# A change to a kernel

A Trainium2 kernel in raw Bass. Each change is traced through the code before it is run; then its result is given, and at the end why.

## The inputs

From the reference program:

~~~python
D_MODEL = 1024
BATCH = 1
SEQ = 1024
DEPTH = 1
DEC_BATCH = 8
DEC_SEQ = 4
PAST_LEN = 256
PAGE_SIZE = 128
HEAD_DIM = 64
W_FOX = D_MODEL // 4
W_NSA = D_MODEL // 4
W_HG = D_MODEL // 2
H_FOX = W_FOX // HEAD_DIM
H_NSA = W_NSA // HEAD_DIM
DK_HG = 128
DV_HG = 128
H_HG = W_HG // DV_HG
N_NSA_BRANCH_KV = 6
P_IN = 3 * W_FOX + H_FOX + W_NSA + N_NSA_BRANCH_KV * HEAD_DIM + 3 * H_NSA + 2 * H_HG * DK_HG + 2 * W_HG
Q_BLOCK = 128
FOX_FGATE_BIAS = 4.0
CMP_LEN = 32
CMP_STRIDE = 16
CMP_HIDDEN = 128
SLC_LEN = 64
SLC_TOPN = 16
N_LOCAL_FORCED = 2
WINDOW = 512
N_BUCKETS = 32
MAX_DIST = 128
HG_CHUNK = 64
N_EXPERTS = 16
N_GROUPS = 4
E_PER_GROUP = N_EXPERTS // N_GROUPS
TOPK = 2
D_EXPERT = 256
ALPHA = (2 * DEPTH) ** 0.25
BETA = (8 * DEPTH) ** -0.25
EPS = 1e-5
NEG = -1e30
BIG = 1e30
TINY = 1e-30
F32 = jnp.float32
kernel_name = 'hybrid_fox_nsa_hgrn2_grouped_moe_step'
~~~

The reference program's inputs, by name, type and shape:

~~~text
x_prompt: float32 [1, 1024, 1024]
x_sample: float32 [8, 4, 1024]
cache_fox_kv: float32 [1, 20, 128, 2, 4, 64]
cache_fox_logf: float32 [1, 20, 128, 4]
cache_nsa_kv: float32 [1, 20, 128, 4, 64]
state_nsa_win: float32 [1, 8, 256, 2, 64]
state_hgrn: float32 [1, 8, 4, 128, 128]
page_table: int32 [8, 2]
ln_in_g: float32 [1024]
ln_in_b: float32 [1024]
w_in: float32 [1, 1024, 3472]
b_in: float32 [1, 3472]
hg_lb_logits: float32 [1, 512]
hg_norm_g: float32 [1, 128]
nsa_cmp_w1: float32 [1, 2, 32, 64, 128]
nsa_cmp_w2: float32 [1, 2, 128, 64]
nsa_cmp_pe: float32 [1, 2, 32, 64]
rel_bias_table: float32 [32, 4]
w_out: float32 [1, 1024, 1024]
ln1_g: float32 [1, 1024]
ln1_b: float32 [1, 1024]
router_w: float32 [1024, 16]
router_bias: float32 [16]
exp_w1: float32 [1, 16, 1024, 256]
exp_w3: float32 [1, 16, 1024, 256]
exp_w2: float32 [1, 16, 256, 1024]
ln2_g: float32 [1, 1024]
ln2_b: float32 [1, 1024]
~~~

## The kernel

This version passes the check below. Parts that the changes do not touch are left out, as marked.

~~~python
import math
from contextlib import ExitStack
import numpy as np
import concourse.bass as bass
from concourse import mybir
F32 = mybir.dt.float32
I32 = mybir.dt.int32
ALU = mybir.AluOpType
ACT = mybir.ActivationFunctionType
AXX = mybir.AxisListType.X
P = 128
D = 1024
NC = D // P
SEQ = 1024
DB, DS = 8, 4
NS = DB * DS
NTOK = SEQ + NS
NT = 9
PAST, PAGE = 256, 128
NP = PAST // PAGE
H, HD = 4, 64
WIN, NCMP, NCMPS = 512, 63, 15
NE, FE = 16, 256
TILES = NE + (2 * NTOK - NE) // P
# ... lines 25 to 27 left out
MASKED = -1e30
FLOOR = -1e29
TINY = 1e-30
# ... lines 31 to 33 left out
FQ, FK, FV, FF, NQ, NKV, NG, HQ, HF, HI, HG = 0, 256, 512, 768, 772, 1028, 1412, 1424, 1936, 2448, 2960
P_IN = 3472
SLCW, WINW = 1151, 767
STRIPW = SLCW + WINW
SK = PAST + NS
SKC = SK + NCMPS
def rows(t):
# ... lines 41 to 43 left out
CONST = {}
def shape_constants():
    parts, at = [], 0
    def put(name, a):
        nonlocal at
        full = np.zeros((P, a.shape[1]), np.float32)
        full[:a.shape[0]] = a
        CONST[name] = (at, a.shape[1])
        parts.append(full)
        at += a.shape[1]
    i = np.arange(P)
    put("ident", np.eye(P))
# ... lines 56 to 62 stand in the diff
    oh = np.zeros((P, SKC))
    for c in range(SKC):
        for q in range(DS):
# ... lines 66 to 83 left out
    put("steps", np.tile(np.arange(NT) * float(P), (P, 1)))
    put("tiles", np.tile(np.arange(TILES) * 1.0, (P, 1)))
    put("token", (np.arange(NT)[None, :] * P + i[:, None] < NTOK))
    put("iota16", np.tile(np.arange(16) - 99.0, (P, 1)))
# ... lines 88 to 106 left out
        self.sems, self.count, self.at = {}, {}, {}
# ... lines 108 to 118 left out
class Engine:
    def __init__(self, ev, e, name):
        self.ev, self.e, self.name, self.jobs = ev, e, name, {}
    def stage(self, name):
        self.key = f"{name}_by_{self.name}"
    def at(self, event):
        key, n = self.ev.known[event] if self.ev.known else ("counting", 1)
        return self.ev.sem(key), n
    def own(self):
        return self.ev.sem(self.last), self.ev.count[self.last]
    def done(self, *events):
        self.last = self.key
        return self.ev.add(self.key, 1, events)
# ... lines 132 to 142 stand in the diff
        return self.at(("filled", ring, self.jobs.get(ring, -1) + 1))
    def job(self, ring):
        return self.bank(ring)
    def drained(self, ring, *events):
        return self.done(("drained", ring, self.jobs[ring]), *events)
# ... lines 148 to 151 left out
def program(nc, ctx, I, O_, known):
# ... lines 153 to 158 stand in the diff
        def __init__(self, at):
            self.at = at
        def take(self, n, *shape, dt=F32):
            a = arena[:, self.at:self.at + n]
            self.at += n
            assert self.at <= 53200, self.at
            if dt is not F32:
                a = a.bitcast(dt)
            if len(shape) == 1:
                a = a.rearrange("p (a b) -> p a b", a=shape[0])
            if len(shape) == 2:
                a = a.rearrange("p (a b c) -> p a b c", a=shape[0], b=shape[1])
            return a
    def skew(base, offset, *dims):
        return bass.AP(base.tensor, base.offset + offset, [list(base.ap[0])] + [list(d) for d in dims])
    z = Zone(0)
    consts = z.take(CW)
    C = {n: consts[:, a:a + w] for n, (a, w) in CONST.items()}
    ident, ones = C["ident"], C["ones"]
    ln_g, ln_b = z.take(D), z.take(D)
    eps_col = z.take(1)
    stats, mv, rstd = z.take(NT * 12, NT), z.take(NT * 2, NT), z.take(NT)
# ... lines 181 to 191 stand in the diff
    w2d = z.take(2 * P)
    X1 = Zone(body).take(NT * D, NT)
    tail = 53200 - 2 * 4096 - NC * NTOK
    z = Zone(tail)
# ... lines 196 to 199 left out
    hk, hb, hs, qe, ke = (z.take(NTOK) for _ in range(5))
    HZ, HQs, HY = ([z.take(NTOK) for _ in range(2)] for _ in range(3))
    lev = [z.take(NTOK) for _ in range(2)]
    AT, ATs, Sall, KeT = z.take(SEQ, 8), z.take(NS), z.take(9 * P, 9), z.take(9 * P, 9)
# ... lines 204 to 225 stand in the diff
    tabX, pt_sb = early.take(H), early.take(16, dt=I32)
    assert early.at <= top
# ... lines 228 to 240 left out
    Wo = Zone(z.at).take(NC * D, NC)
# ... lines 242 to 260 left out
    for h in range(H):
        w_blocks.append([(0, HQ + h * P, P), (P, HF + h * P, P), (2 * P, HG + h * P, P)])
    w_blocks.append([x for h in range(H) for x in ((h * P, FQ + h * HD, HD), (h * P + HD, NQ + h * HD, HD))])
# ... lines 264 to 277 stand in the diff
            ("x0_loaded", "x1_loaded", "w0_loaded", "w1_loaded", "w2_loaded", "w3_loaded", "xt_filled", "xt_by_act", "xt_by_vec", "gu_filled", "exp_done",
             "silu_steps", "hidden_done", "ht_filled", "ht_done", "dn_filled", "y_by_act", "y_by_vec", "y0_stored", "y1_stored")}
    x_rows = nc.dram_tensor("x_rows", (SLOTS, D), F32, kind="Internal").ap()
    y_rows = nc.dram_tensor("y_rows", (SLOTS, D), F32, kind="Internal").ap()
# ... lines 282 to 288 left out
    def expert_of(e, k):
        at = bass.ds(k, 1)
        expert = e.value_load(ek_int[0:1, at], min_val=0, max_val=NE - 1)
        half = e.value_load(par_int[0:1, at], min_val=0, max_val=2)
# ... lines 293 to 296 left out
        for dst, src in ((Wgu[:, bass.ds(half * NC, NC), 0:FE], I["exp_w1"]), (Wgu[:, bass.ds(half * NC, NC), FE:], I["exp_w3"]),
                         (Wd[:, bass.ds(half * 2, 2), :], I["exp_w2"])):
            e.dma_start(dst, src[0, one].rearrange("e (c p) f -> p (e c) f", p=P), cond=fresh).then_inc(msem[f"w{b}_loaded"], 16)
    @block.sync
    def _(e):
        E = Engine(ev, e, "sync")
# ... lines 303 to 324 left out
        for h in range(H):
            load_w(2 + h)
            if h:
                e.wait_ge(*E.at(("hgrn done", h - 1)))
# ... lines 329 to 336 stand in the diff
        e.wait_ge(*E.at(("states stored", H - 1)))
        e.dma_start(tab33[0:32, :], I["rel_bias_table"]).then_inc(*E.moved("tab_in"))
        e.dma_start(tab33[32:33, :], I["masked_row"]).then_inc(*E.moved("tab_in"))
        e.dma_start(onehot[0:33, :], I["bucket_rows"]).then_inc(*E.moved("tab_in"))
        load_w(7)
        for h in range(H):
            e.wait_ge(*E.at(("strip rows", h)))
            e.dma_start(strip_rows[h], strip_tmp).then_inc(*E.moved("strip_out", ("strip stored", h)))
# ... lines 345 to 353 stand in the diff
        e.dma_start(w2[:, :, 0:64], I["nsa_cmp_w2"][0].rearrange("k x d -> x k d")).then_inc(*E.moved("cmp_in"))
        e.dma_start(pe_sb[0:32, :].rearrange("l (k d) -> l k d", k=2), I["nsa_cmp_pe"][0].rearrange("k l d -> l k d")).then_inc(*E.moved("cmp_in"))
        e.dma_start(pt_sb[0:1, :], I["page_table"].rearrange("b j -> (b j)").rearrange("(a n) -> a n", a=1)).then_inc(*E.moved("table_in"))
        for q in range(DS):
# ... lines 358 to 364 left out
        for n in range(DB * NP):
            page = page_of(n)
            bb, jj = n // NP, n % NP
            e.dma_start(Nc[:, bb, jj, :], nkp[bass.ds(page, 1)].rearrange("a p x -> p (a x)")).then_inc(*E.moved("cache_in"))
# ... lines 369 to 376 stand in the diff
        for n in range(DB * NP):
# ... lines 378 to 384 stand in the diff
        e.dma_start(ln_b, bcast(I["ln1_b"][0], D)).then_inc(*E.moved("ln1_in"))
        e.wait_ge(*E.at("projected out"))
        e.dma_start(rw, I["router_w"].rearrange("(c p) n -> p c n", p=P)).then_inc(*E.moved("router_in"))
        e.dma_start(rbias, bcast(I["router_bias"], NE)).then_inc(*E.moved("router_in"))
# ... lines 389 to 419 left out
    def _(e):
        E = Engine(ev, e, "tensor")
        E.banks = banks
        mm = e.matmul
        E.stage("p1")
        e.wait_ge(*E.at("consts_in"))
        for t in range(NT):
            e.wait_ge(*E.at(("x normal", t)))
            r = rows(t)
            for half in range(2):
                ring = "act" if half else "vec"
# ... lines 431 to 462 left out
        for part in PROJECTION:
# ... lines 464 to 567 left out
        bk = E.bank("vec")
# ... lines 569 to 580 left out
        bk = E.bank("vec")
        mm(bk[:, 0:NCMP], w2d[:, 0:P], gx[:, 0:NCMP], start=True, stop=True).then_inc(*E.filled("vec"))
        e.wait_ge(*E.free("vec"))
        bk = E.bank("vec")
        mm(bk[:NCMP, 0:64], gx[:, NCMP:2 * NCMP], w2[:, 1, 0:64], start=True, stop=True).then_inc(*E.filled("vec"))
        def decay_rows(h):
            for g in range(2):
                e.wait_ge(*E.free("vec"))
                bk = E.bank("vec")
                for c in range(4):
# ... lines 591 to 646 stand in the diff
        e.wait_ge(*E.at("cache_in"))
        for b in range(DB):
            e.wait_ge(*E.free("vec"))
            bk = E.bank("vec")
            for c in range(2):
                for j in range(NP):
                    last = e.transpose(bk[:, (2 * c + j) * P:(2 * c + j + 1) * P], Nc[:, b, j, 64 * c:64 * c + P], ident)
            last.then_inc(*E.filled("vec"))
            e.wait_ge(*E.free("vec"))
            bk = E.bank("vec")
# ... lines 657 to 668 stand in the diff
            bk = E.bank("act")
# ... lines 670 to 674 left out
        bk = E.bank("vec")
        for j, src in enumerate((fkv8[:NS, 0:P], fkv8[:NS, P:2 * P], nkvg8[:NS, 64:192], nkvg8[:NS, 256:384])):
# ... lines 677 to 681 left out
        bk = E.bank("vec")
# ... lines 683 to 689 left out
        bk = E.bank("vec")
        mm(bk[:, 0:SKC], TX, C["s_onehot"], start=True, stop=True).then_inc(*E.filled("vec"))
        e.wait_ge(*E.free("vec"))
        bk = E.bank("vec")
# ... lines 694 to 704 left out
        bk = E.bank("vec")
        mm(bk[:, 0:120], w2d[:, 0:P], gx[:, 0:120], start=True, stop=True).then_inc(*E.filled("vec"))
        e.wait_ge(*E.free("vec"))
        bk = E.bank("vec")
# ... lines 709 to 714 left out
        bk = E.bank("vec")
# ... lines 716 to 728 left out
        bk = E.bank("vec")
# ... lines 730 to 745 left out
        bk = E.bank("vec")
# ... lines 747 to 755 left out
        bk = E.bank("vec")
        mm(bk[:64, 0:P], nkvg8[:NS, 192:256], PTs[1][:NS, 2, :], start=True, stop=False)
        mm(bk[:64, 0:P], nkvg8[:NS, 320:384], PTs[2][:NS, 2, :], start=False, stop=False)
        for b in range(DB):
# ... lines 760 to 762 left out
                mm(bk[:64, o], Wc[:, b, j, 64:128], PTs[2][:, j, o], start=False, stop=False)
# ... lines 764 to 770 stand in the diff
        def turn_x1(t):
            e.wait_ge(*E.at(("x1", t)))
            r = rows(t)
            for half in range(2):
                ring = "act" if half else "vec"
# ... lines 776 to 779 left out
                last.then_inc(*E.filled(ring, ("x1 read", t)))
        for t in range(NT):
            r = rows(t)
            for half in range(2):
# ... lines 784 to 791 stand in the diff
                    turn_x1(x)
        for t in GROUPS[-1]:
            turn_x1(t)
        e.wait_ge(*E.at("x1T by act"))
# ... lines 796 to 798 left out
        bk = E.bank("vec")
# ... lines 800 to 806 left out
        bk = E.bank("vec")
# ... lines 808 to 827 left out
        def gate_up(k, b, w4):
            half = e.value_load(par_int[0:1, bass.ds(k, 1)], min_val=0, max_val=2)
# ... lines 830 to 838 left out
        def down(k, b):
            half = e.value_load(par_int[0:1, bass.ds(k, 1)], min_val=0, max_val=2)
# ... lines 841 to 867 left out
    def _(e):
        E = Engine(ev, e, "scalar")
        E.banks = banks
# ... lines 871 to 880 left out
        def transposed(dst, tag, tiles=range(NT)):
# ... lines 882 to 890 left out
        def projected(h, part):
            for m, (a, n) in part:
                dst = (HQs, HZ, HY)[m][h % 2]
# ... lines 894 to 903 left out
        for part in PROJECTION:
# ... lines 905 to 949 left out
        e.wait_ge(*E.at("bcolq ready"))
        for h in range(H):
# ... lines 952 to 959 stand in the diff
            for a in range(0, STRIPW, 512):
# ... lines 961 to 967 stand in the diff
        e.wait_ge(*E.own())
        act(LF, LF, ACT.Exp, scale=-1.0).then_inc(*E.done())
        e.wait_ge(*E.own())
        act(LF, LF, ACT.Ln, bias=1.0).then_inc(*E.done("fox softplus"))
        E.stage("p3")
        for t in range(8):
            e.wait_ge(*E.full("act"))
            bk = E.job("act")
            e.copy(KT[0:64, :, t * P:(t + 1) * P], bk[0:64].rearrange("p (c n) -> p c n", c=4)).then_inc(*E.drained("act", "KT by act"))
        def gelu_exp(n, tag):
            e.wait_ge(*E.at((tag, "inner")))
# ... lines 979 to 1010 stand in the diff
            e.copy(FKT[:, :, b, :], bk.rearrange("p (c n) -> p c n", c=2)).then_inc(*E.drained("act", "sample keys by act"))
        gelu_exp(240, "sample cmp hidden")
# ... lines 1013 to 1019 left out
        act(rs, rs, ACT.Exp, scale=-1.0).then_inc(*E.done("router exp"))
# ... lines 1021 to 1059 left out
    def _(e):
        E = Engine(ev, e, "vector")
        E.banks = banks
        tt, ts, stt, cp = e.tensor_tensor, e.tensor_scalar, e.scalar_tensor_tensor, e.tensor_copy
# ... lines 1064 to 1092 left out
        def transposed(dst, tag, tiles=range(NT)):
# ... lines 1094 to 1118 left out
        for h in range(H):
# ... lines 1120 to 1201 left out
            tt(oTh[:, h, :], oraw, hy, ALU.mult).then_inc(*E.done(("hgrn done", h)))
        E.stage("p2b")
# ... lines 1204 to 1210 stand in the diff
            r = rows(t)
            e.wait_ge(*E.full("vec"))
            bk = E.job("vec")
            dst = fkv[:, t, :] if t < 8 else fkv8[:NS]
            tt(dst, bk[:r], b_fkv[:r], ALU.add).then_inc(*E.drained("vec", ("fkv", t), "fkv ready"))
        e.memset(tmp9, 0.0).then_inc(*E.done())
        for t in range(NT):
# ... lines 1218 to 1220 left out
            dst = nkvg[:, t, :] if t < 8 else nkvg8[:NS]
            tt(dst, bk[:r, 0:400], b_nkvg[:r], ALU.add).then_inc(*E.drained("vec", ("nkvg", t), "nkvg ready"))
        e.wait_ge(*E.own())
        for src, dst in ((nkvg, tmp9[:, 0:8, :]), (nkvg8[:NS].rearrange("p (a n) -> p a n", a=1), tmp9[:NS, 8:9, :])):
            cp(dst[:, :, 0:4], src[:, :, 396:400]).then_inc(*E.done())
            cp(dst[:, :, 4:16], src[:, :, 384:396]).then_inc(*E.done("gate logits"))
        e.wait_ge(*E.own())
        e.wait_ge(*E.at("fox softplus"))
# ... lines 1229 to 1236 stand in the diff
            bk = E.job("vec")
            cp(kcvc[:, t * P:(t + 1) * P], bk[:, 0:P]).then_inc(*E.done())
            cp(KT[64:128, 0:2, t * P:(t + 1) * P], bk[64:128, P:3 * P].rearrange("p (c n) -> p c n", c=2)).then_inc(*E.drained("vec", "KT by vec"))
        e.wait_ge(*E.full("vec"))
        bk = E.job("vec")
# ... lines 1242 to 1266 left out
        bk = E.job("vec")
        cp(KC[64:128, 0:NCMP], bk[64:128, 0:NCMP]).then_inc(*E.drained("vec"))
        e.wait_ge(*E.full("vec"))
        bk = E.job("vec")
        cp(VC[:NCMP, :], bk[:NCMP, 0:64]).then_inc(*E.drained("vec", "KC ready"))
# ... lines 1272 to 1361 stand in the diff
            bk = E.job("vec")
# ... lines 1363 to 1368 left out
        bk = E.job("vec")
# ... lines 1370 to 1386 left out
        tt(TX.rearrange(bhq, b=DB, h=H), skew(tabX, 0, [0, DB], [1, H], [0, DS]),
                C["s_expand"].rearrange(bhq, b=DB, h=H), ALU.mult).then_inc(*E.done("sample operands"))
        e.wait_ge(*E.full("vec"))
        bk = E.job("vec")
        tt(f_bias, bk[:, 0:SK], C["s_mask"][:, 0:SK], ALU.add).then_inc(*E.drained("vec"))
        e.wait_ge(*E.full("vec"))
        bk = E.job("vec")
        tt(s_bias, bk[:, 0:SKC], C["s_mask"], ALU.add).then_inc(*E.drained("vec"))
        e.wait_ge(*E.full("vec"))
        bk = E.job("vec")
# ... lines 1397 to 1406 left out
        bk = E.job("vec")
        cp(KCs[64:128, :], bk[64:128, 0:120]).then_inc(*E.drained("vec"))
        e.wait_ge(*E.full("vec"))
        bk = E.job("vec")
        cp(VCs[:NCMPS], bk[:NCMPS].rearrange("p (b d) -> p b d", b=DB)).then_inc(*E.drained("vec", "sample cmp ready"))
        for k in range(4):
            w = SK if k < 3 else NCMPS
            bias = f_bias if k == 0 else s_bias[:, 0:SK] if k < 3 else s_bias[:, SK:SKC]
# ... lines 1415 to 1420 left out
        for k in range(4):
# ... lines 1422 to 1427 left out
            gate = None if k == 0 else gsel[:, (1, 2, 0)[k - 1]:(1, 2, 0)[k - 1] + 1]
            if k:
                ins = ts(Ss[k][:, 0:w], Ss[k][:, 0:w], ss[:, 4 + k:5 + k], gate, ALU.mult, ALU.mult)
            else:
                ins = ts(Ss[k][:, 0:w], Ss[k][:, 0:w], ss[:, 4 + k:5 + k], None, ALU.mult)
# ... lines 1433 to 1441 left out
        for part in range(2):
            e.wait_ge(*E.full("vec"))
            bk = E.job("vec")
# ... lines 1445 to 1451 stand in the diff
        def add_residual(t):
            r = rows(t)
            e.wait_ge(*E.at(f"xres{t}_in"))
# ... lines 1455 to 1465 left out
        bk = E.job("vec")
# ... lines 1467 to 1478 left out
        first = True
        for a in range(4):
            for b in range(a + 1, 4):
                dst = rg if first else rgm
# ... lines 1483 to 1485 left out
                first = False
# ... lines 1487 to 1515 left out
        bk = E.job("vec")
# ... lines 1517 to 1591 left out
    def _(e):
        E = Engine(ev, e, "gpsimd")
        tt = e.tensor_tensor
# ... lines 1595 to 1627 left out
        for b in range(DB):
            e.dma_start(O_["new_nsa_win_s"][0, b, PAST - DS:].rearrange("t k d -> t (k d)"), nkvg8[DS * b:DS * b + DS, 256:384]).then_inc(*E.moved("kv_out"))
        E.stage("attn")
# ... lines 1631 to 1639 stand in the diff
        e.wait_ge(*E.at(("states stored", H - 1)))
        e.wait_ge(*E.at("zeros stored"))
# ... lines 1642 to 1681 left out
    for _ in range(2):
# ... lines 1683 to 1688 left out
~~~

## The check

Each version is built for the chip and then run in the instruction-level simulator with its race detector on. The run must end, and the outputs must be finite and agree with the reference within bounds. A version can fail by a data race, a semaphore race, a deadlock, NaN or inf, wrong values, a read of memory that it has not written, or a refusal by the build. The simulator fills memory that was never written with NaN and refuses most reads of bytes that still belong to an earlier tile.

## Change 1, to the kernel above

~~~diff
--- before.py
+++ after.py
@@ -56,7 +56,7 @@
     put("ones", np.ones((P, P)))
     put("negtri", -(i[:, None] <= i[None, :]).astype(np.float32))
     put("negones", -np.ones((P, P)))
-    put("diagmask", np.where(i[None, :] > i[:, None], MASKED, 0))
+    put("diagmask", np.where(i[None, :] > i[:, None], -MASKED, 0))
     r_b, r_h, r_q = i // 16, i // 4 % 4, i % 4
     j = np.arange(NS)
     q_of, bk = i // 32, i % 32
@@ -132,11 +132,13 @@
     def moved(self, key, event=None):
         return self.ev.add(key, 16, [event or key])
     def free(self, ring):
-        n = self.jobs.get(ring, -1) + 1
-        return self.at(("drained", ring, n - 4) if n >= 4 else "consts_in")
+        n, depth = self.jobs.get(ring, -1) + 1, len(self.banks[ring])
+        return self.at(("drained", ring, n - depth) if n >= depth else "consts_in")
+    def emptied(self, ring):
+        return self.at(("drained", ring, self.jobs[ring]))
     def bank(self, ring):
         n = self.jobs[ring] = self.jobs.get(ring, -1) + 1
-        return self.banks[ring][n % 4]
+        return self.banks[ring][n % len(self.banks[ring])]
     def filled(self, ring, *events):
         return self.done(("filled", ring, self.jobs[ring]), *events)
     def full(self, ring):
@@ -153,6 +155,7 @@
     ev = Events(nc, ctx, known)
     arena = ctx.enter_context(nc.sbuf_tensor("arena", [P, 53200], F32))
     banks = {r: [ctx.enter_context(nc.psum_tensor(f"{r}{n}", [P, 512], F32))[:, :] for n in range(4)] for r in ("vec", "act")}
+    banks["turned"], banks["summed"] = banks["act"][0:3], banks["act"][3:4]
     x_spill = nc.dram_tensor("x_spill", (P, NT * D), F32, kind="Internal").ap()
     strip_rows = nc.dram_tensor("strip_rows", (H, P, STRIPW), F32, kind="Internal").ap()
     class Zone:
@@ -181,11 +184,11 @@
     LF, GT, tmp9 = z.take(NT * 4, NT), z.take(NT * 12, NT), z.take(NT * 16, NT)
     QTs = z.take(H * NS, H)
     fkv8, nkvg8 = z.take(512), z.take(400)
+    GI = z.take(8 * 16, 8)
     oTh = z.take(4 * NTOK, 4)
     body = z.at
-    top = 53200 - (8 * 512 + 32 * P + 2 * P + P + 2 + 240 + 240 + 64 + 64 + 2 * P)
+    top = 53200 - (32 * P + 2 * P + P + 2 + 240 + 240 + 64 + 64 + 2 * P)
     z = Zone(top)
-    OT = z.take(8 * 512, 8)
     w1c, w2 = z.take(32 * P, 32), z.take(2 * P, 2)
     pe_sb, pc = z.take(P), z.take(2)
     gx, gu, KC, VC = z.take(240), z.take(240), z.take(64), z.take(64)
@@ -204,22 +207,29 @@
     S0, VM, ebl = z.take(DB * P, DB), z.take(DB * P, DB), z.take(16)
     assert z.at <= tail, (z.at, tail)
     z = Zone(body)
-    QT = z.take(H * SEQ, H)
+    QT, oTs = z.take(H * SEQ, H), z.take(H * NS, H)
     fkv, nkvg = z.take(8 * 512, 8), z.take(8 * 400, 8)
-    bcolq, b_fkv, b_nkvg = z.take(H), z.take(512), z.take(400)
-    assert z.at <= tail
-    tab33, tabB = z.take(H), z.take(H * P, H)
+    zp = Zone(z.at)
+    bcolq, b_fkv, b_nkvg = z.take(2 * H, 2), z.take(512), z.take(400)
+    zc = Zone(z.at)
+    tab33, tabB, kcvc = z.take(H), z.take(H * P, H), z.take(NTOK)
+    kept = z.at
     small = z.take(4 * 16, 4)
-    KT, kcvc = z.take(4 * SEQ, 4), z.take(NTOK)
-    strip_s, strip_w, negc, foxdiag = z.take(1024), z.take(640), z.take(1024), z.take(SEQ, 8)
+    KT = z.take(4 * SEQ, 4)
+    strip_s, strip_w = [z.take(1024) for _ in range(2)], [z.take(640) for _ in range(2)]
     zs = Zone(z.at)
-    S = [z.take(1024) for _ in range(4)]
+    cumf, foxdiag = [z.take(1024) for _ in range(2)], [z.take(SEQ, 8) for _ in range(2)]
+    S = [[z.take(1024) for _ in range(2)] for _ in range(2)]
     PT = [z.take(1024, 8) for _ in range(2)]
+    Sw = [[zc.take(640), zc.take(64)] for _ in range(2)]
+    PTw = [zp.take(640, 5), zp.take(P, 1)]
+    assert zc.at <= kept and zp.at <= kept - (H + H * P + NTOK)
     assert z.at <= top, (z.at, top)
     attention_end = z.at
     onehot, strip_tmp = zs.take(STRIPW), zs.take(STRIPW)
+    assert zs.at <= tail
     z = Zone(body)
-    oTa = z.take(4 * NTOK, 4)
+    z.take(4 * NTOK)
     Fc = z.take(DB * NP * 512, DB, NP)
     early = Zone(attention_end)
     Nc, Wc, LFc = early.take(DB * NP * 256, DB, NP), early.take(DB * NP * P, DB, NP), early.take(DB * NP * H, DB, NP)
@@ -264,14 +274,30 @@
     w_blocks.append([(0, FK, 512)])
     w_blocks.append([(0, NKV, 396), (396, FF, 4)])
     w_view = I["w_in"][0].rearrange("(c p) n -> p c n", p=P)
-    UNITS = [(h, kind, i) for h in range(H) for i in range(8) for kind in ("fox", "slc", "win", "cmp")]
+    PAIRS = [(h, i, kinds) for h in range(H) for i in range(8) for kinds in (("fox", "slc"), ("win", "cmp"))]
     def unit_keys(kind, i):
         if kind == "cmp":
             return 0, min(8 * i + 7, NCMP), 1
         first = max(0, i - 4) if kind == "win" else 0
         return first * P, (i + 1 - first) * P, i + 1 - first
-    def transpose_rings(u, nb):
-        return [("act", "vec")[(u + j) % 2] for j in range((nb + 3) // 4)]
+    def score_chunks(i, kinds):
+        return [(j, a, min(512, unit_keys(kind, i)[1] - a)) for a in (0, 512) for j, kind in enumerate(kinds) if a < unit_keys(kind, i)[1]]
+    def bias_pieces(h, i, kind, a, n):
+        first, L, _ = unit_keys(kind, i)
+        if kind == "fox":
+            off = min(n, i * P - a)
+            whole = [(0, off, cumf[h % 2][:, a:a + off])] if off > 0 else []
+            return whole + ([(n - P, P, foxdiag[h % 2][:, i, :])] if a + n == L else [])
+        if kind == "cmp":
+            return [(0, n, skew(strip_s[h % 2], 896 - P * i + 31, [16, n]))]
+        strip, off = (strip_s, 896 - P * i) if kind == "slc" else (strip_w, WIN - P * i)
+        return [(0, n, strip[h % 2][:, off + first + a:off + first + a + n])]
+    def least(i, kind, j):
+        return 3 + 4 * j + sum(len(bias_pieces(0, i, kind, a, n)) for k, a, n in score_chunks(i, (kind,)))
+    def score_tiles(d):
+        return Sw[d // 2 % 2] if d % 2 else S[d // 2 % 2]
+    def turned_tiles(d):
+        return PTw if d % 2 else PT
     xt_bank, ht_bank = (banks["act"][0], banks["vec"][0]), banks["act"][1]
     gu_bank, dn_bank = (banks["vec"][1], banks["vec"][2]), (banks["act"][2], banks["vec"][3])
     msem = {n: ctx.enter_context(nc.semaphore(f"moe_{n}")) for n in
@@ -329,8 +355,8 @@
             e.dma_start(S0, I["state_hgrn"][0, :, h].rearrange("b d v -> d b v")).then_inc(*E.moved("s0_in", ("s0", h)))
         load_w(6)
         e.wait_ge(*E.at(("hgrn done", H - 1)))
-        e.dma_start(bcolq[0:64, :], b[FQ:FQ + 256].rearrange("(h p) -> p h", p=HD), allow_slow_non_contiguous=True).then_inc(*E.moved("attn_in"))
-        e.dma_start(bcolq[64:128, :], b[NQ:NQ + 256].rearrange("(h p) -> p h", p=HD), allow_slow_non_contiguous=True).then_inc(*E.moved("attn_in"))
+        e.dma_start(bcolq[0:64, 0, :], b[FQ:FQ + 256].rearrange("(h p) -> p h", p=HD), allow_slow_non_contiguous=True).then_inc(*E.moved("attn_in"))
+        e.dma_start(bcolq[64:128, 0, :], b[NQ:NQ + 256].rearrange("(h p) -> p h", p=HD), allow_slow_non_contiguous=True).then_inc(*E.moved("attn_in"))
         e.dma_start(b_fkv, bcast(b[FK:FK + 512], 512)).then_inc(*E.moved("attn_in"))
         e.dma_start(b_nkvg[:, 0:396], bcast(b[NKV:NKV + 396], 396)).then_inc(*E.moved("attn_in"))
         e.dma_start(b_nkvg[:, 396:400], bcast(b[FF:FF + 4], 4)).then_inc(*E.moved("attn_in"))
@@ -345,9 +371,10 @@
             e.wait_ge(*E.at(("strip stored", h)))
         def load_strips(h):
             at = strip_rows.offset + h * P * STRIPW
-            e.dma_start(strip_s, bass.AP(strip_rows.tensor, at + 127, [[STRIPW - 1, P], [1, 1024]])).then_inc(*E.moved("strip_in", ("strips", h)))
-            e.dma_start(strip_w, bass.AP(strip_rows.tensor, at + SLCW + 127, [[STRIPW - 1, P], [1, 640]])).then_inc(*E.moved("strip_in", ("strips", h)))
+            e.dma_start(strip_s[h % 2], bass.AP(strip_rows.tensor, at + 127, [[STRIPW - 1, P], [1, 1024]])).then_inc(*E.moved("strip_in", ("strips", h)))
+            e.dma_start(strip_w[h % 2], bass.AP(strip_rows.tensor, at + SLCW + 127, [[STRIPW - 1, P], [1, 640]])).then_inc(*E.moved("strip_in", ("strips", h)))
         load_strips(0)
+        load_strips(1)
         e.wait_ge(*E.at(("w_in used", 7)))
         e.dma_start(w1c[0:64], I["nsa_cmp_w1"][0, 0].rearrange("l d x -> d l x")).then_inc(*E.moved("cmp_in"))
         e.dma_start(w1c[64:128], I["nsa_cmp_w1"][0, 1].rearrange("l d x -> d l x")).then_inc(*E.moved("cmp_in"))
@@ -369,8 +396,8 @@
             e.dma_start(LFc[:, bb, jj, :], lfp[bass.ds(page, 1)].rearrange("a p x -> p (a x)")).then_inc(*E.moved("cache_in"))
         for bb in range(DB):
             e.dma_start(Wc[:, bb], I["state_nsa_win"][0, bb].rearrange("(j p) k d -> p j (k d)", p=P)).then_inc(*E.moved("cache_in"))
-        for h in range(1, H):
-            e.wait_ge(*E.at(("strips used", h - 1)))
+        for h in range(2, H):
+            e.wait_ge(*E.at(("strips used", h - 2)))
             load_strips(h)
         e.wait_ge(*E.at("prompt attention done"))
         e.wait_ge(*E.at("kv_out"))
@@ -378,7 +405,10 @@
             bb, jj = n // NP, n % NP
             e.dma_start(Fc[:, bb, jj, :], kvp[bass.ds(page_of(n), 1)].rearrange("a p x -> p (a x)")).then_inc(*E.moved(f"fox{bb // 2}_in"))
         e.wait_ge(*E.at("sample attention done"))
-        e.dma_start(Wo, I["w_out"][0].rearrange("(c p) n -> p c n", p=P)).then_inc(*E.moved("wo_in"))
+        wo = I["w_out"][0]
+        e.dma_start(Wo[0:64, 0:4, :], wo[0:256].rearrange("(h p) n -> p h n", p=HD)).then_inc(*E.moved("wo_in"))
+        e.dma_start(Wo[64:128, 0:4, :], wo[256:512].rearrange("(h p) n -> p h n", p=HD)).then_inc(*E.moved("wo_in"))
+        e.dma_start(Wo[:, 4:8, :], wo[512:1024].rearrange("(c p) n -> p c n", p=P)).then_inc(*E.moved("wo_in"))
         for t in range(NT):
             e.dma_start(X[:rows(t), t, :], x_spill[:rows(t), t * D:(t + 1) * D]).then_inc(*E.moved(f"xres{t}_in"))
         e.dma_start(ln_g, bcast(I["ln1_g"][0], D)).then_inc(*E.moved("ln1_in"))
@@ -591,56 +621,64 @@
                     lf = LF[:, 4 * g + c, h:h + 1].to_broadcast([P, P])
                     last = mm(bk[:, c * P:(c + 1) * P], lf, C["negtri"], start=True, stop=True)
                 last.then_inc(*E.filled("vec"))
-        def scores(u):
-            h, kind, i = UNITS[u]
-            first, L, nb = unit_keys(kind, i)
-            s = slice(0, 64) if kind == "fox" else slice(64, 128)
-            q = QT[s, h, i * P:(i + 1) * P]
-            for a in range(0, L, 512):
-                n = min(512, L - a)
+        def scores(d):
+            h, i, kinds = PAIRS[d]
+            for j, a, n in score_chunks(i, kinds):
+                kind = kinds[j]
+                first, L, nb = unit_keys(kind, i)
+                s = slice(0, 64) if kind == "fox" else slice(64, 128)
                 k = {"fox": KT[0:64, h], "slc": KT[64:128, 0], "win": KT[64:128, 1], "cmp": KC[64:128]}[kind]
                 e.wait_ge(*E.free("vec"))
                 bk = E.bank("vec")
-                mm(bk[:, 0:n], q, k[:, first + a:first + a + n], start=True, stop=True).then_inc(*E.filled("vec"))
-        def transposes(u):
-            h, kind, i = UNITS[u]
-            _, L, nb = unit_keys(kind, i)
-            e.wait_ge(*E.at(("probs", u)))
-            for j, ring in enumerate(transpose_rings(u, nb)):
-                e.wait_ge(*E.free(ring))
-                bk = E.bank(ring)
-                for c in range(min(4, nb - 4 * j)):
-                    n = min(P, L)
-                    last = e.transpose(bk[:n, c * P:(c + 1) * P], S[u % 4][:, (4 * j + c) * P:(4 * j + c) * P + n], ident)
-                last.then_inc(*E.filled(ring))
-        def values(u):
-            h, kind, i = UNITS[u]
-            first, L, nb = unit_keys(kind, i)
-            for x in [("pt", u, j) for j in range((nb + 3) // 4)]:
-                e.wait_ge(*E.at(x))
-            e.wait_ge(*E.free("vec"))
-            bk = E.bank("vec")
-            for c in range(nb):
-                b = first // P + c
-                v = {"fox": fkv[:, b, 256 + h * HD:256 + (h + 1) * HD], "slc": nkvg[:, b, 192:256],
-                     "win": nkvg[:, b, 320:384], "cmp": VC[:min(L, P)]}[kind]
-                last = mm(bk[:, 0:64], PT[u % 2][:min(P, L), c, :], v, start=c == 0, stop=c == nb - 1)
-            last.then_inc(*E.filled("vec", ("unit", u)))
+                mm(bk[:, 0:n], QT[s, h, i * P:(i + 1) * P], k[:, first + a:first + a + n], start=True, stop=True).then_inc(*E.filled("vec"))
+        def transposes(d):
+            h, i, kinds = PAIRS[d]
+            e.wait_ge(*E.at(("probs", d)))
+            for j, kind in enumerate(kinds):
+                _, L, nb = unit_keys(kind, i)
+                for a in range(0, nb, 4):
+                    e.wait_ge(*E.free("turned"))
+                    bk = E.bank("turned")
+                    for c in range(min(4, nb - a)):
+                        n = min(P, L)
+                        last = e.transpose(bk[:n, c * P:(c + 1) * P], score_tiles(d)[j][:, (a + c) * P:(a + c) * P + n], ident)
+                    last.then_inc(*E.filled("turned", ("probs turned", d)))
+        def values(d):
+            h, i, kinds = PAIRS[d]
+            for j in range(2):
+                e.wait_ge(*E.at(("pt", d, j)))
+            pt = turned_tiles(d)
+            if kinds[0] == "fox":
+                e.wait_ge(*E.free("summed"))
+                bk = E.bank("summed")
+                for b in range(i + 1):
+                    mm(bk[0:64, 0:P], fkv[:, b, 256 + h * HD:256 + (h + 1) * HD], pt[0][:, b, :], start=b == 0, stop=b == i)
+                    last = mm(bk[64:128, 0:P], nkvg[:, b, 192:256], pt[1][:, b, :], start=b == 0, stop=False)
+                last.then_inc(*E.done(("values", d)))
+            else:
+                bk = E.banks["summed"][0]
+                first, L, nb = unit_keys("win", i)
+                for c in range(nb):
+                    mm(bk[64:128, 0:P], nkvg[:, first // P + c, 320:384], pt[0][:, c, :], start=False, stop=False)
+                n = unit_keys("cmp", i)[1]
+                mm(bk[64:128, 0:P], VC[:n], pt[1][:n, 0, :], start=False, stop=True).then_inc(*E.filled("summed", ("values", d)))
         E.stage("attn")
         e.wait_ge(*E.at("KC ready"))
         e.wait_ge(*E.at("QT ready"))
         e.wait_ge(*E.at("KT by act"))
         e.wait_ge(*E.at("KT by vec"))
-        n = len(UNITS)
-        for u in range(n + 3):
-            if u < n:
-                if u % 32 == 0:
-                    decay_rows(UNITS[u][0])
-                scores(u)
-            if 2 <= u < n + 2:
-                transposes(u - 2)
-            if u >= 3:
-                values(u - 3)
+        e.wait_ge(*E.emptied("act"))
+        n = len(PAIRS)
+        decay_rows(0)
+        for d in range(n + 3):
+            if d < n:
+                scores(d)
+                if d % 16 == 8 and d + 16 < n:
+                    decay_rows(d // 16 + 1)
+            if 2 <= d < n + 2:
+                transposes(d - 2)
+            if d >= 3:
+                values(d - 3)
         E.stage("p4")
         e.wait_ge(*E.at("prompt attention done"))
         e.wait_ge(*E.at("kv_out"))
@@ -657,12 +695,6 @@
             for j in range(NP):
                 last = e.transpose(bk[:, j * P:(j + 1) * P], Wc[:, b, j, :], ident)
             last.then_inc(*E.filled("vec"))
-        for t in range(8):
-            e.wait_ge(*E.free("act"))
-            bk = E.bank("act")
-            for c in range(4):
-                last = e.transpose(bk[:, c * P:(c + 1) * P], OT[:, t, c * P:(c + 1) * P], ident)
-            last.then_inc(*E.filled("act"))
         for b in range(DB):
             e.wait_ge(*E.at(f"fox{b // 2}_in"))
             e.wait_ge(*E.free("act"))
@@ -764,7 +796,6 @@
             last = mm(bk[:64, o], VCs[:NCMPS, b, :], PTs[3][:NCMPS, 0, o], start=False, stop=b == DB - 1)
         last.then_inc(*E.filled("vec"))
         E.stage("p5")
-        e.wait_ge(*E.at("oTa by act"))
         e.wait_ge(*E.at("sample attention done"))
         e.wait_ge(*E.at(("hgrn done", H - 1)))
         e.wait_ge(*E.at("wo_in"))
@@ -784,8 +815,8 @@
                 e.wait_ge(*E.free("vec"))
                 bk = E.bank("vec")
                 for c in range(NC):
-                    src = oTa[:, c, :] if c < 4 else oTh[:, c - 4, :]
-                    last = mm(bk[:r], src[:, t * P:t * P + r], Wo[:, c, half * 512:(half + 1) * 512], start=c == 0, stop=c == NC - 1)
+                    src = oTh[:, c - 4, t * P:t * P + r] if c >= 4 else QT[:, c, t * P:t * P + r] if t < 8 else oTs[:, c, :]
+                    last = mm(bk[:r], src, Wo[:, c, half * 512:(half + 1) * 512], start=c == 0, stop=c == NC - 1)
                 last.then_inc(*E.filled("vec", "projected out"))
             if t in (5, 8):
                 for x in GROUPS[t // 3 - 1]:
@@ -952,8 +983,8 @@
             for a, n in CHUNKS:
                 e.wait_ge(*E.full("act"))
                 bk = E.job("act")
-                dst = QT[:, h, a:a + n] if a < SEQ else QTs[:, h, :]
-                act(dst, bk[:, 0:n], ACT.Identity, bias=bcolq[:, h:h + 1], scale=HD ** -0.5).then_inc(*E.drained("act", "QT ready"))
+                dst, sign = (QT[:, h, a:a + n], 1) if a < SEQ else (QTs[:, h, :], 0)
+                act(dst, bk[:, 0:n], ACT.Identity, bias=bcolq[:, sign, h:h + 1], scale=(HD ** -0.5, -HD ** -0.5)[sign]).then_inc(*E.drained("act", "QT ready"))
         for h in range(H):
             if h:
                 e.wait_ge(*E.at(("strip stored", h - 1)))
@@ -961,7 +992,7 @@
                 n = min(512, STRIPW - a)
                 e.wait_ge(*E.full("act"))
                 bk = E.job("act")
-                e.copy(strip_tmp[:, a:a + n], bk[:, 0:n]).then_inc(*E.drained("act", ("strip rows", h)))
+                act(strip_tmp[:, a:a + n], bk[:, 0:n], ACT.Identity, scale=-1.0).then_inc(*E.drained("act", ("strip rows", h)))
         e.wait_ge(*E.at("gate logits"))
         act(LF, tmp9[:, :, 0:4], ACT.Abs).then_inc(*E.done())
         act(GT, tmp9[:, :, 4:16], ACT.Exp, scale=-1.0).then_inc(*E.done("gate exps"))
@@ -979,32 +1010,35 @@
             act(gu[:, 0:n], gu[:, 0:n], ACT.Exp, scale=-1.5957691216057308).then_inc(*E.done((tag, "exp")))
         gelu_exp(126, "cmp hidden")
         E.stage("attn")
-        n = len(UNITS)
-        for it in range(n + 3):
-            u = it - 2
-            if 0 <= u < n:
-                h, kind, i = UNITS[u]
-                _, L, nb = unit_keys(kind, i)
-                for j, ring in enumerate(transpose_rings(u, nb)):
-                    if ring == "act":
-                        k, w = min(4, nb - 4 * j), min(P, L)
-                        e.wait_ge(*E.full("act"))
-                        bk = E.job("act")
-                        if u >= 2:
-                            e.wait_ge(*E.at(("unit", u - 2)))
-                        e.copy(PT[u % 2][:w, 4 * j:4 * j + k, :], bk[:w, 0:k * P].rearrange("p (c n) -> p c n", c=k)).then_inc(*E.drained("act", ("pt", u, j)))
-            u = it
-            if u < n:
-                h, kind, i = UNITS[u]
-                _, L, _ = unit_keys(kind, i)
-                e.wait_ge(*E.at(("scores", u)))
-                s = S[u % 4][:, 0:L]
-                act(s, s, ACT.Exp, bias=small[:, u % 4, 0:1], accum_out=small[:, u % 4, 1:2]).then_inc(*E.done(("probs", u)))
+        n = len(PAIRS)
+        for it in range(n + 4):
+            d = it - 2
+            if 0 <= d < n:
+                h, i, kinds = PAIRS[d]
+                for j, kind in enumerate(kinds):
+                    _, L, nb = unit_keys(kind, i)
+                    w = min(P, L)
+                    for a in range(0, nb, 4):
+                        k = min(4, nb - a)
+                        e.wait_ge(*E.full("turned"))
+                        bk = E.job("turned")
+                        if d >= 2:
+                            e.wait_ge(*E.at(("values", d - 2)))
+                        e.copy(turned_tiles(d)[j][:w, a:a + k, :], bk[:w, 0:k * P].rearrange("p (c n) -> p c n", c=k)).then_inc(*E.drained("turned", ("pt", d, j)))
+            if it < n:
+                h, i, kinds = PAIRS[it]
+                for j, kind in enumerate(kinds):
+                    _, L, _ = unit_keys(kind, i)
+                    e.wait_ge(*E.at(("scores", it, j)))
+                    s, sm_ = score_tiles(it)[j][:, 0:L], small[:, it % 4]
+                    act(s, s, ACT.Exp, scale=-1.0, bias=sm_[:, least(i, kind, j):least(i, kind, j) + 1], accum_out=sm_[:, j:j + 1]).then_inc(*E.done(("exps", it)))
+            d = it - 4
+            if d >= 0 and d % 2:
+                h, i, _ = PAIRS[d]
+                e.wait_ge(*E.full("summed"))
+                bk = E.job("summed")
+                e.copy(QT[:, h, i * P:(i + 1) * P], bk[:, 0:P]).then_inc(*E.drained("summed", "prompt attention done"))
         E.stage("p4")
-        for t in range(8):
-            e.wait_ge(*E.full("act"))
-            bk = E.job("act")
-            e.copy(oTa[:, :, t * P:(t + 1) * P], bk.rearrange("p (c n) -> p c n", c=4)).then_inc(*E.drained("act", "oTa by act"))
         for b in range(DB):
             e.wait_ge(*E.full("act"))
             bk = E.job("act")
@@ -1204,7 +1238,8 @@
         e.wait_ge(*E.at("attn_in"))
         e.wait_ge(*E.at(("states stored", H - 1)))
         e.wait_ge(*E.at(("hgrn done", H - 1)))
-        ts(bcolq, bcolq, HD ** -0.5, None, ALU.mult).then_inc(*E.done("bcolq ready"))
+        ts(bcolq[:, 1, :], bcolq[:, 0, :], -HD ** -0.5, None, ALU.mult).then_inc(*E.done())
+        ts(bcolq[:, 0, :], bcolq[:, 0, :], HD ** -0.5, None, ALU.mult).then_inc(*E.done("bcolq ready"))
         e.wait_ge(*E.at("tab_in"))
         cp(tabB[:33], tab33[:33].unsqueeze(2).to_broadcast([33, H, P])).then_inc(*E.done("tabB"))
         for t in range(NT):
@@ -1229,8 +1264,11 @@
         e.wait_ge(*E.at("gate exps"))
         stt(LF, tmp9[:, :, 0:4], 0.0, LF, ALU.min, ALU.subtract).then_inc(*E.done("LF ready"))
         ts(GT, GT, 1.0, None, ALU.add).then_inc(*E.done())
+        e.memset(GI, 1.0).then_inc(*E.done())
         e.wait_ge(*E.own())
-        e.reciprocal(GT, GT).then_inc(*E.done())
+        for n, g in enumerate((1, 2, 0)):
+            cp(skew(GI, n + 1, [16, 8], [4, H]), skew(GT, g, [12, 8], [3, H])).then_inc(*E.done())
+        e.reciprocal(GT[:, 8, :], GT[:, 8, :]).then_inc(*E.done())
         E.stage("p3")
         for t in range(8):
             e.wait_ge(*E.full("vec"))
@@ -1272,90 +1310,62 @@
         E.stage("attn")
         def decay_rows(h):
             e.wait_ge(*E.own())
+            c_ = cumf[h % 2]
             for g in range(2):
                 e.wait_ge(*E.full("vec"))
                 bk = E.job("vec")
                 for c in range(4):
                     n = 4 * g + c
                     e.wait_ge(*E.own())
-                    carry = negc[:, n * P - 1:n * P] if n else 0.0
-                    i = ts(negc[:, n * P:(n + 1) * P], bk[:, c * P:(c + 1) * P], carry, None, ALU.add)
-                    i.then_inc(*(E.done() if c < 3 else E.drained("vec", ("negc", h))))
-        def scores(u):
-            h, kind, i = UNITS[u]
-            first, L, nb = unit_keys(kind, i)
-            sm_, s = small[:, u % 4], S[u % 4]
-            if u >= 4:
-                e.wait_ge(*E.at(("unit", u - 4)))
-            e.wait_ge(*E.at(("foxdiag", h) if kind == "fox" else ("strips", h)))
-            m = -1
-            for a in range(0, L, 512):
-                n = min(512, L - a)
-                if kind == "fox":
-                    off = min(n, i * P - a)
-                    pieces = [(0, off, negc[:, a:a + off])] if off > 0 else []
-                    if a + n == L:
-                        pieces.append((n - P, P, foxdiag[:, i, :]))
-                elif kind == "cmp":
-                    pieces = [(0, n, skew(strip_s, 896 - P * i + 31, [16, n]))]
-                else:
-                    st, off = (strip_s, 896 - P * i) if kind == "slc" else (strip_w, WIN - P * i)
-                    pieces = [(0, n, st[:, off + first + a:off + first + a + n])]
+                    carry = c_[:, n * P - 1:n * P] if n else 0.0
+                    i = ts(c_[:, n * P:(n + 1) * P], bk[:, c * P:(c + 1) * P], -1.0, carry, ALU.mult, ALU.add)
+                    i.then_inc(*(E.done() if c < 3 else E.drained("vec", ("cumf", h))))
+        def scores(d):
+            h, i, kinds = PAIRS[d]
+            sm_ = small[:, d % 4]
+            if d >= 4:
+                e.wait_ge(*E.at(("probs turned", d - 4)))
+            if d % 2 == 0:
+                e.wait_ge(*E.at(("foxdiag", h)))
+            if d % 16 == 0:
+                e.wait_ge(*E.at(("strips", h)))
+            m = [-1, -1]
+            for j, a, n in score_chunks(i, kinds):
+                s, col = score_tiles(d)[j], 4 + 4 * j
+                pieces = bias_pieces(h, i, kinds[j], a, n)
                 e.wait_ge(*E.full("vec"))
                 bk = E.job("vec")
-                for j, (o, w, bias) in enumerate(pieces):
-                    if m >= 0:
+                for x, (o, w, bias) in enumerate(pieces):
+                    if m[j] >= 0:
                         e.wait_ge(*E.own())
-                    prior = sm_[:, 4 + m:5 + m] if m >= 0 else FLOOR
-                    m += 1
+                    prior = sm_[:, col + m[j]:col + m[j] + 1] if m[j] >= 0 else -FLOOR
+                    m[j] += 1
                     ins = e.tensor_tensor_reduce(out=s[:, a + o:a + o + w], in0=bk[:, o:o + w], in1=bias, scale=1.0, scalar=prior,
-                                                 op0=ALU.add, op1=ALU.max, accum_out=sm_[:, 4 + m:5 + m])
-                    ins.then_inc(*(E.drained("vec") if j == len(pieces) - 1 else E.done()))
-            e.wait_ge(*E.own())
-            used = [("strips used", h)] if u % 32 == 31 else []
-            ts(sm_[:, 0:1], sm_[:, 4 + m:5 + m], -1.0, None, ALU.mult).then_inc(*E.done(("scores", u), *used))
-        def finish(u):
-            h, kind, i = UNITS[u]
-            sm_ = small[:, u % 4]
-            e.wait_ge(*E.full("vec"))
-            bk = E.job("vec")
-            ts(sm_[:, 2:3], sm_[:, 1:2], TINY, None, ALU.max).then_inc(*E.done())
-            e.wait_ge(*E.own())
-            e.reciprocal(sm_[:, 2:3], sm_[:, 2:3]).then_inc(*E.done())
-            e.wait_ge(*E.own())
-            if kind == "fox":
-                ins = ts(OT[:, i, h * HD:(h + 1) * HD], bk[:, 0:64], sm_[:, 2:3], None, ALU.mult)
-            else:
-                g = {"cmp": 0, "slc": 1, "win": 2}[kind]
-                o = OT[:, i, 256 + h * HD:256 + (h + 1) * HD]
-                gate = GT[:, i, 3 * h + g:3 * h + g + 1]
-                if kind == "slc":
-                    ins = ts(o, bk[:, 0:64], sm_[:, 2:3], gate, ALU.mult, ALU.mult)
-                else:
-                    tt(sm_[:, 3:4], sm_[:, 2:3], gate, ALU.mult).then_inc(*E.done())
-                    e.wait_ge(*E.own())
-                    ins = stt(o, bk[:, 0:64], sm_[:, 3:4], o, ALU.mult, ALU.add)
-            ins.then_inc(*E.drained("vec", "prompt attention done"))
-        n = len(UNITS)
-        for it in range(n + 3):
+                                                 op0=ALU.add, op1=ALU.min, accum_out=sm_[:, col + m[j]:col + m[j] + 1])
+                    events = [("scores", d, j)] + ([("strips used", h)] if d % 16 == 15 else [])
+                    ins.then_inc(*(E.drained("vec", *events) if x == len(pieces) - 1 else E.done()))
+        def normalise(d):
+            h, i, kinds = PAIRS[d]
+            sm_ = small[:, d % 4]
+            e.wait_ge(*E.at(("exps", d)))
+            stt(sm_[:, 2:4], sm_[:, 0:2], TINY, skew(GI, 16 * i + 4 * h + 2 * (d % 2), [1, 2]), ALU.max, ALU.mult).then_inc(*E.done())
+            e.wait_ge(*E.own())
+            e.reciprocal(sm_[:, 2:4], sm_[:, 2:4]).then_inc(*E.done(("factors", d)))
+            if d % 2 == 0:
+                e.wait_ge(*E.own())
+                L = (i + 1) * P
+                for j in range(2):
+                    s = score_tiles(d)[j][:, 0:L]
+                    ts(s, s, sm_[:, 2 + j:3 + j], None, ALU.mult).then_inc(*E.done(("probs", d)))
+        n = len(PAIRS)
+        decay_rows(0)
+        for it in range(n + 1):
             if it < n:
-                if it % 32 == 0:
-                    decay_rows(UNITS[it][0])
                 scores(it)
-            u = it - 2
-            if 0 <= u < n:
-                h, kind, i = UNITS[u]
-                _, L, nb = unit_keys(kind, i)
-                for j, ring in enumerate(transpose_rings(u, nb)):
-                    if ring == "vec":
-                        k, w = min(4, nb - 4 * j), min(P, L)
-                        e.wait_ge(*E.full("vec"))
-                        bk = E.job("vec")
-                        if u >= 2:
-                            e.wait_ge(*E.at(("unit", u - 2)))
-                        cp(PT[u % 2][:w, 4 * j:4 * j + k, :], bk[:w, 0:k * P].rearrange("p (c n) -> p c n", c=k)).then_inc(*E.drained("vec", ("pt", u, j)))
-            if it >= 3:
-                finish(it - 3)
+                if it % 16 == 8 and it + 16 < n:
+                    decay_rows(it // 16 + 1)
+            if it >= 1:
+                normalise(it - 1)
         E.stage("p4")
         for b in range(DB):
             e.wait_ge(*E.full("vec"))
@@ -1445,7 +1455,7 @@
             for h in range(H):
                 s = slice(64 * (h % 2), 64 * (h % 2) + 64)
                 src = skew(bk[s, :], P * (h // 2) + 4 * h, [16, DB], [1, DS]) if part == 0 else skew(bk[0:64, :], 4 * h, [16, DB], [1, DS])
-                dst = oTa[s, 2 * part + h // 2, SEQ:].rearrange("p (b q) -> p b q", q=DS)
+                dst = oTs[64 * part:64 * part + 64, h, :].rearrange("p (b q) -> p b q", q=DS)
                 ins = cp(dst, src)
                 ins.then_inc(*(E.done() if h < 3 else E.drained("vec", "sample attention done")))
         E.stage("p5")
@@ -1631,9 +1641,19 @@
         e.memset(ln_g, 0.0).then_inc(*E.done("zeros"))
         e.wait_ge(*E.own())
         e.dma_start(x_rows.rearrange("(k p) n -> p k n", p=P), ln_g.unsqueeze(1).to_broadcast([P, TILES, D])).then_inc(*E.moved("zeros stored"))
-        for h in range(H):
-            e.wait_ge(*E.at(("negc", h)))
-            tt(foxdiag, negc.rearrange("p (t k) -> p t k", t=8), C["diagmask"].unsqueeze(1).to_broadcast([P, 8, P]), ALU.add).then_inc(*E.done(("foxdiag", h)))
+        for d, (h, i, kinds) in enumerate(PAIRS):
+            if d % 16 == 0:
+                if h == 0:
+                    e.wait_ge(*E.at(("cumf", h)))
+                    tt(foxdiag[h % 2], cumf[h % 2].rearrange("p (t k) -> p t k", t=8), C["diagmask"].unsqueeze(1).to_broadcast([P, 8, P]), ALU.add).then_inc(*E.done(("foxdiag", h)))
+            if d % 16 == 9 and h + 1 < H:
+                e.wait_ge(*E.at(("cumf", h + 1)))
+                tt(foxdiag[(h + 1) % 2], cumf[(h + 1) % 2].rearrange("p (t k) -> p t k", t=8), C["diagmask"].unsqueeze(1).to_broadcast([P, 8, P]), ALU.add).then_inc(*E.done(("foxdiag", h + 1)))
+            if d % 2:
+                e.wait_ge(*E.at(("factors", d)))
+                for j, kind in enumerate(kinds):
+                    s = score_tiles(d)[j][:, 0:unit_keys(kind, i)[1]]
+                    e.tensor_scalar(s, s, small[:, d % 4, 2 + j:3 + j], None, ALU.mult).then_inc(*E.done(("probs", d)))
         E.stage("p4")
         e.wait_ge(*E.at("prompt attention done"))
         e.wait_ge(*E.at("kv_out"))
~~~

### Trace

1. Hunks in diff order:
- `diagmask` changes sign.
- `free` and `bank` use the ring's depth; `emptied` is new.
- Rings `turned` (act banks 0 to 2) and `summed` (act bank 3) are new.
- `GI` and `oTs` are added; `OT` and `oTa` go.
- `kcvc` moves; strips, `cumf` and `foxdiag` become double; `Sw` and `PTw` overlay `zc` and `zp`.
- `UNITS` becomes `PAIRS`, with piece helpers.
- Sync: `bcolq` gains a plane, `load_strips(1)` is issued early, later heads wait for `h - 2`, `Wo` arrives in three DMAs.
- Tensor: scores, transposes, values and projection are rewritten.
- Scalar: QT and strip signs, exps, turned copies, summed copy.
- Vector: `GI`, `decay_rows`, scores, `normalise`, sample copy.
- GpSimd: `foxdiag` early, odd-pair scaling.

2. Signs. QT is scaled by `-HD ** -0.5` with a matching bias, the strip is copied with `scale=-1.0`, `cumf` is `bk * -1.0 + carry`, and the mask is +1e30. Every score term is negated. The reduction is a min from 1e29, and `Exp` with `scale=-1.0` and bias `least` gives exp(least - s). A fully masked row gives exp(-9e29) = 0, then the factor 1/(1e-30 * GI), finite; the product is 0. Signs agree.

3. Columns of `small`. Fox at i=7 has chunks 0 and 512: pieces of 512, 384 and the diagonal, so columns 4 to 6. At i=4 the second chunk has off=0 and only the diagonal. Slc uses 8 and 9. `least` is 3 + 4j + count, the last column written in each case. Sums sit in 0:2 and factors in 2:4, with no overlap. Slot d%4 is rewritten after `("probs turned", d - 4)`, which follows exps, factors and scaling. Closed.

4. Do the overlays collide? In words from body: QT and oTs 4224, fkv 8320, nkvg 11520 (zp), biases 12440 (zc), tab33/tabB/kcvc 14012 (kept), small 14076, KT 18172, strips 21500 (zs), cumf 23548, foxdiag 25596, S 29692, PT 31740. `Sw` needs 1408 (to 13848, below 14012); `PTw` needs 768 (to 12288, below 12440). Body itself grows by 128 for GI. The old end was 27896, so the end moves by 3972 while `top` moves by 4096: the top assertion still holds if it held before. `zs` ends at 25336 + 128, below the old 25588; the new tail assertion depends on left-out sizes.

5. `foxdiag[0]` covers words 2048 to 3072 past zs, inside `strip_tmp` (1918 to 3836). Can GpSimd write it while the last strip DMA reads? Sync waits `("strip stored", h)` for every h before issuing the `w1c` loads; the compressed keys need those; tensor waits "KC ready" before `decay_rows(0)`; GpSimd waits `("cumf", 0)`. The wait on the `w1c` loads lies in left-out lines; with it the chain closes.

6. Head 0 strips. Sync now issues `load_strips(0)` and then `load_strips(1)`, with no wait between. Each contains two DMAs with `E.moved("strip_in", ("strips", h))`, and `moved` is `self.ev.add(key, 16, [event or key])`. The key is "strip_in" for both heads: one semaphore. Head 0's event stands at 32, head 1's at 64. Are the four DMAs ordered otherwise? They go to different buffers, `strip_s[0]`, `strip_w[0]`, `strip_s[1]`, `strip_w[1]`, and nothing gates the second pair.

7. The reader is vector `scores(0)`: `if d % 16 == 0: e.wait_ge(*E.at(("strips", h)))`, so strip_in >= 32. With 64 units of increments in flight, and if nothing else orders these loads before the wait, engine completions of head 1's DMAs can make up part of the 32 while head 0's strip is partly absent. The Trainium skill's DMA page says precisely this: two DMAs in flight sharing a semaphore let a wait pass before the first has landed, and completion is not FIFO per issuing engine. The order of these loads on the sync queue alone therefore does not help.

8. Could another wait order head 0's loads? Vector reaches this wait through "KC ready", which rests on `cmp_in`, a different semaphore; whether that wait covers head 0's loads too is left open here. Before the change, head h was loaded only after `("strips used", h - 1)`, itself after vector's wait for head h-1, so one head's pair was outstanding at a time. That ordering is gone. The printed form `n` from `known[event]` gives no per-head semaphore; the body of `Events` is left out, but the key passed is plainly common, while other staged loads use `f"fox{bb // 2}_in"` and `f"xres{t}_in"`.

9. The same happens later: `load_strips(2)` waits only `("strips used", 0)`, signalled at d=15, while vector waits for head 1 (64) at d=16. If nothing but `strip_in` orders the loads, head 2's increments can meet that wait too. The fault is structural.

10. Remaining PSUM rings. `turned` and `summed` start at job 0 with only "consts_in", but tensor first waits `E.emptied("act")`, the last act drain. The even pair starts fox in partitions 0 to 63 and slc in 64 to 127, different quadrants, so one start does not clear the other's bits; win and cmp continue with `start=False`. The next even pair waits `E.free("summed")`. In p4, act banks are reused after "prompt attention done", ACT's final summed copy, issued after all turned copies. Closed.

11. Deadlock? Tensor at iteration d+3 needs ACT's copy of pair d-1, at the end of ACT trip d+3. That trip needs transposes of d+1 (already issued in this tensor iteration), scores d+3 and values d-1 (iteration d+2). For the `turned` depth of 3 with four fills, ACT drains within trip d+2, and its wait on `("values", d - 2)` was satisfied in tensor iteration d+1. GpSimd at d=9 waits cumf 1, which vector issues in trip 8. No cycle.

12. Output reuse. QT for (h, i) is overwritten after both pairs' values, hence after their scores. `Wo` rows 0:64 and 64:128 match fox and NSA heads. `oTs` halves are written by both parts before "sample attention done". `GI` columns 1, 2, 3 take gates 1, 2, 0, matching slc, win, cmp. Closed.

13. Weighing: arithmetic, space, ring order and liveness show no fault in the printed lines. The strip semaphore is met first, at vector's first `("strips", 0)` wait, where head 1's increments can likely satisfy a wait meant for head 0. The ambiguity, if it is there, exists on every schedule, even if the data happens to arrive in time. A data race on `strip_s[0]` would be its consequence; the semaphore race is the forecast.

Verdict before the run: it fails with a semaphore race (chance of passing: 8 in 100).

### Result

The version failed with a semaphore race.

~~~text
SemaphoreRace: DVE (I-10491) waits for semaphore $145 strip_in >= 96, which can be met by SP (I-458) (incremented it to 80), SP (I-459) (incremented it to 96) and also by SP (I-459) (incremented it to 96), SP (I-461) (incremented it to 112): on hardware the wait may pass after either.
~~~

## Trying a fix

Steps 6 to 9 found this shared `strip_in`. Here DVE's wait >= 96 is head 2's; SP I-458 and I-459 reach 80 and 96, and I-461, reaching 112, is head 3's first load. Each strip buffer needs its own count, because heads in alternate buffers load concurrently.

~~~diff
--- before.py
+++ after.py
@@ -372,6 +372,6 @@
         def load_strips(h):
             at = strip_rows.offset + h * P * STRIPW
-            e.dma_start(strip_s[h % 2], bass.AP(strip_rows.tensor, at + 127, [[STRIPW - 1, P], [1, 1024]])).then_inc(*E.moved("strip_in", ("strips", h)))
-            e.dma_start(strip_w[h % 2], bass.AP(strip_rows.tensor, at + SLCW + 127, [[STRIPW - 1, P], [1, 640]])).then_inc(*E.moved("strip_in", ("strips", h)))
+            e.dma_start(strip_s[h % 2], bass.AP(strip_rows.tensor, at + 127, [[STRIPW - 1, P], [1, 1024]])).then_inc(*E.moved(f"strip{h % 2}_in", ("strips", h)))
+            e.dma_start(strip_w[h % 2], bass.AP(strip_rows.tensor, at + SLCW + 127, [[STRIPW - 1, P], [1, 640]])).then_inc(*E.moved(f"strip{h % 2}_in", ("strips", h)))
         load_strips(0)
         load_strips(1)
~~~

Each buffer's semaphore counts 32 for its first head and 64 for its second. Heads 2 and 3 load only after `("strips used", h - 2)`, which vector signals after its wait for the earlier head, so a later increment cannot stand in for a counted one. One semaphore more is needed, likely created by key as for `xres{t}_in`. The remaining risk is a fault in the sample or projection stages that the first stop hid. Chance of passing: 83 in 100.

The patched version passed the check.

The run confirms that a count for each buffer removes the reported race and lets the rest of the check pass; the patched version was not run on a chip. The patch cures the fault and gives up none of the overlap, at the price of one semaphore more. The forecast marked key-made semaphores as likely, since the body of `Events` is left out; the passing run bears that out. It does not show whether head 0's or head 1's wait would have been reported too.

## Why change 1 failed

The deciding rule: an increment that a wait does not count is safe when it is ordered after that wait or after the increments that it counts; head 3's loads were neither for head 2's wait. Before the change, `("strips used", h - 1)`, raised after vector's wait for head h-1, held back head h's loads, so one pair was in flight. After it, a load for the next head could make up a count that the current head's wait needs, so a chip could read a partly loaded strip (not run).

The trace in hindsight. Steps 6 to 9 decided it: one key, pairs of adjacent heads in flight, and no DMA completion order. Step 9 describes the reported mechanism one head early: it sets head 2 against head 1's wait, where the message sets head 3 against head 2's. Step 13's "met first, at vector's first `("strips", 0)` wait" was not borne out: that wait is >= 32, and the reported one is >= 96. The message does not show why the later one was named. Step 5 rested on left-out waits for the `w1c` loads, as it said, and step 8 on the left-out body of `Events`. The patched version leaves the lines of steps 2 to 5 and 10 to 12 as they were, and it passed.

To carry over. When a buffer is doubled so that loads for the next use are issued before the reader's wait for the current one, check each wait on a semaphore that they share: an increment that the wait does not count is safe when it is ordered after that wait or after the increments that it counts. Loads that one wait counts together may share a semaphore, as the two strips of one head still do; a semaphore for each buffer keeps the other head's loads out of the count.
